# A change to a kernel

A Trainium2 kernel in raw Bass. Each change is traced through the code before it is run; then its result is given, and at the end why.

## The inputs

From the reference program:

~~~python
D_MODEL = 1024
BATCH = 1
SEQ = 256
DEPTH = 2
D_MIX = D_MODEL
SSD_WIDTH = D_MIX // 2
SSD_HEAD_DIM = 64
SSD_HEADS = SSD_WIDTH // SSD_HEAD_DIM
SSD_GROUPS = 2
SSD_STATE = 64
SSD_CONV = 4
SSD_CONV_DIM = SSD_WIDTH + 2 * SSD_GROUPS * SSD_STATE
SSD_CHUNK = 128
DT_MIN = 0.001
DT_MAX = 0.1
HGRN_WIDTH = D_MIX // 4
HGRN_HEAD_DIM = 64
HGRN_HEADS = HGRN_WIDTH // HGRN_HEAD_DIM
HGRN_CHUNK = 16
GATE_FLOOR = 1e-30
RET_WIDTH = D_MIX // 4
RET_HEAD_DIM = 64
RET_HEADS = RET_WIDTH // RET_HEAD_DIM
RET_CHUNK = 128
ROPE_BASE = 10000.0
IN_WIDTHS = (SSD_WIDTH, SSD_CONV_DIM, SSD_HEADS,
             HGRN_WIDTH, HGRN_WIDTH, HGRN_WIDTH, HGRN_WIDTH,
             RET_WIDTH, RET_WIDTH, RET_WIDTH, RET_WIDTH)
D_IN = SSD_WIDTH + SSD_CONV_DIM + SSD_HEADS + 4 * HGRN_WIDTH + 4 * RET_WIDTH
N_GROUPS = 4
EXPERTS_PER_GROUP = 8
N_EXPERTS = N_GROUPS * EXPERTS_PER_GROUP
TOP_K = 2
D_EXPERT = D_MODEL // 4
ADA_SCALE = 0.5
EPS = 1e-6
N_MIXERS = 2
N_A = (DEPTH + 1) // 2
def setup_inputs(seed=0):
    out = dict(first_inputs(seed))
    for name, value in second_inputs(seed + 1).items():
        if name != "x":
            out[name + "_2"] = value
    return out
def setup_inputs(seed=0):
    import zlib
    import numpy as np
    out = dict(_drawn_inputs(seed))
    spreads = {}
    factors = {'norm_ffn_g': 2.729,
     'conv_b': 3.522,
     'ssd_norm_g': 4.012,
     'hgrn_lower_bounds': 6.0,
     'hgrn_norm_g': 6.261,
     'b_grp': 5.473,
     'b_exp': 3.978,
     'ffn_conv_b_2': 6.947,
     'rg_conv_b_2': 4.184,
     'rg_ba_2': 51.11,
     'rg_bx_2': 21.554,
     'gla_b_alpha_2': 8.0}
    for name, (base, spread) in spreads.items():
        noise = np.random.default_rng([zlib.crc32(name.encode()), seed]).standard_normal(out[name].shape)
        drawn = base * np.exp(spread * noise) if base else spread * noise
        out[name] = jnp.asarray(drawn.astype(out[name].dtype))
    for name, factor in factors.items():
        out[name] = (out[name] * factor).astype(out[name].dtype)
    return out
~~~

## The kernel

This version passes the check below. Parts that the changes do not touch are left out, as marked.

~~~python
from contextlib import ExitStack, nullcontext
import numpy as np
import concourse.bass as bass
from concourse import mybir
F32 = mybir.dt.float32
U32 = mybir.dt.uint32
ALU = mybir.AluOpType
ACT = mybir.ActivationFunctionType
AX = mybir.AxisListType
P = 128
D = 1024
T = 256
KT = D // P
# ... lines 14 to 24 left out
RG_BLOCKS, RG_CONV, RG_C = 4, 4, 8.0
GLA_HEADS, GLA_DK, GLA_DV, GLA_RANK, GLA_TAU = 4, 128, 256, 16, 16.0
D_FF = ((8 * D // 3 + 127) // 128) * 128
FT = D_FF // P
# ... lines 29 to 53 left out
OFFSET, _at = {}, 0
for _name, _width in COLS.items():
    OFFSET[_name] = _at
# ... lines 57 to 62 stand in the diff
IN_WIDTHS = {"hf": 256, "hq": 256, "bc": 256, "dt": SSD_HEADS, "rq": 256, "xs0": 256, "rk": 256, "xs1": 256, "tok": 512,
             "hg": 256, "rg": 256, "z0": 256, "z1": 256}
CONV_AT = {"bc": 4, "xs0": 0, "xs1": 2}
# ... lines 66 to 82 left out
class Signal:
    def __init__(self, sem, places):
        self.sem, self.n, self.places = sem, 0, places
    def tick(self, *events):
        self.n += 1
        return self.mark(*events)
    def mark(self, *events):
        for event in events:
            self.places[event] = (self.sem, self.n)
# ... lines 92 to 95 left out
    def then_inc(self, sem, n):
        return self
    def wait_ge(self, sem, n):
        return self
# ... lines 100 to 112 left out
def weight_order():
    out = [("ada", 0, i) for i in range(4)]
    for l in range(DEPTH):
# ... lines 116 to 121 left out
        beside = {("in", l, "tok"): 4, ("in", l, "rg"): 5, ("in", l, "z1"): 6, ("out", l, 1): 7, ("gate_up", l, 0, 0): 8,
                  ("gate_up", l, 0, 1): 9, ("gate_up", l, 0, 2): 10, ("gate_up", l, 0, 3): 11}
        for key in main:
            if key in beside:
                out.append(("ada", l, beside[key]))
            elif key in [("gate_up", l, max(p, 1), 1) for p in MOE_ADA]:
# ... lines 128 to 135 stand in the diff
    for m in range(KT):
        out += later[8 + m:9 + m] + [("ffn_down", 0, m)]
    out += [("gla_in", 0, i) for i in (1, 0, 2, 3, 4, 5)] + [("gla_out", 0, 0), ("gla_out", 0, 1)]
# ... lines 139 to 141 left out
    def __init__(self, tensor, size, at=0):
        self.tensor, self.size, self.at = tensor, size, at
    def take(self, *shape):
        n = int(np.prod(shape))
        ap = self.tensor[:, self.at:self.at + n]
        self.at += n
        assert self.at <= self.size, self.at
        if len(shape) == 2:
            return ap.rearrange("p (a b) -> p a b", b=shape[1])
        if len(shape) == 3:
            return ap.rearrange("p (a b c) -> p a b c", b=shape[1], c=shape[2])
        return ap
class MixerSpace:
    def __init__(self, a, beside):
        take = a.take
        self.conv, self.o, self.mixed = take(6, T), take(4, T), take(4, T)
        self.silu_z, self.sig_hg, self.silu_rg = take(4, T), take(2, T), take(2, T)
        self.v_tok, self.xs_tok = take(2, 512), take(2, 512)
# ... lines 160 to 165 left out
        self.cols8, self.sq = take(4, 8), take(4, T)
        self.ra, self.rb = self.silu_z[:, 0:2, :], self.silu_z[:, 2:4, :]
        self.rs = beside[:, 0:4 * TRI].rearrange("p (n t) -> p n t", n=4)
        self.expo = beside[:, 0:4 * T].rearrange("p (n t) -> p n t", n=2)
        self.both = beside[:, 4 * T:8 * T].rearrange("p (n t) -> p n t", n=2)
class MoeSpace:
    def __init__(self, a):
        take = a.take
# ... lines 174 to 192 left out
        a.at = mark
# ... lines 194 to 196 left out
class RgSpace:
    def __init__(self, a):
        take = a.take
        self.xc, self.gate = take(KT, T), take(KT, T)
        self.r, self.i, self.decay, self.mult = take(KT, T), take(KT, T), take(KT, T), take(KT, T)
# ... lines 202 to 213 stand in the diff
class Levels:
    halves = LEVELS + [P]
    def __init__(self, tag, space, q, k, cum, heads, nt):
        self.tag, self.q, self.k, self.cum, self.heads, self.nt = tag, q, k, cum, heads, nt
        self.scores, self.expo, self.both = space.scores, space.expo, space.both
# ... lines 219 to 230 left out
        half = self.halves[n]
# ... lines 232 to 237 left out
def two_stacks_kernel(nc, weights, table, x_in, out):
    with ExitStack() as ctx:
# ... lines 240 to 243 left out
        RING_UNITS, ADA_UNITS = 8, 2
        ARENA = 17408
# ... lines 246 to 259 left out
        banks = [ctx.enter_context(nc.psum_tensor(f"bank{i}", [P, 512], F32)) for i in range(8)]
# ... lines 261 to 264 left out
        PE = Signal(sem("s_tensor"), places)
        V = Signal(sem("s_vector"), places)
        S = Signal(sem("s_scalar"), places)
# ... lines 268 to 274 left out
        def at(*event):
            if counting[0]:
                return places.get(event, (s_out, 1))
            return places[event]
# ... lines 279 to 282 left out
        owner, unit, offset, beside, counts = [None] * RING_UNITS, 0, 0, [None] * ADA_UNITS, [0, 0]
        for key in order:
# ... lines 285 to 307 left out
        def piece(key, nk):
            start, n, _ = where[number[key]]
            return ring[:, start:start + n].rearrange("p (k n) -> p k n", k=nk)
        def col(name, i=0, n=1, parts=P):
            o = OFFSET[name] + i
            return tab[0:parts, o:o + n]
        mix = MixerSpace(Arena(arena, ARENA), squares_flat)
        mo = MoeSpace(Arena(arena, ARENA))
        rg = RgSpace(Arena(arena, ARENA))
        gl = GlaSpace(Arena(arena, ARENA))
        ff = FfnSpace(Arena(arena, ARENA))
        hg_levels = [Levels(("hg", l), mix, mix.hq, mix.hk, mix.cum_f, [(n // 2, 64 * (n % 2), 64) for n in range(4)], 2)
                     for l in range(DEPTH)]
        gla_levels = Levels(("gla",), gl, gl.q, gl.k, gl.cum, [(n, 0, P) for n in range(4)], 4)
        ident, ones = col("ident", 0, P), col("ones", 0, P)
        mean_all, mean_256, mean_head = col("mean_all", 0, P), col("mean_256", 0, P), col("mean_head", 0, P)
        dt_u, dt_e, dt, cum = [mix.dts[:, n, :] for n in range(4)]
# ... lines 325 to 328 left out
        def pairs(bank):
            return bank.rearrange("p (a t) -> p a t", t=T)
# ... lines 331 to 338 left out
        ROT = {"mix": (0, 1), "rg": (0, 1, 2, 3), "gla": (0, 1, 2, 3), "ffn": (0, 1, 3, 5, 6, 7)}
        STAGES = [("mix", 0), ("moe", 0), ("mix", 1), ("moe", 1), ("rg", 0), ("ffn", 0), ("gla", 1), ("ffn", 1)]
        NORM_OF = {("mix", 0): 0, ("moe", 0): 1, ("mix", 1): 2, ("moe", 1): 3, ("rg", 0): 5, ("ffn", 0): 7,
# ... lines 342 to 347 left out
        def tensor_program(pe):
            def feature_bank(w, m0, ncols, rhs, nk, bank, *events, norm=None):
                tiles = -(-ncols // P)
                for m in range(m0, min(m0 + 2, tiles)):
                    width = min(P, ncols - m * P)
                    for k in range(nk):
                        if norm is not None and m == m0:
                            pe.wait_ge(*at("h", norm, k))
                        ins = pe.matmul(bank[0:width, (m - m0) * T:(m - m0 + 1) * T], w[:, k, m * P:m * P + width],
                                        rhs[:, k, :], start=(k == 0), stop=(k == nk - 1))
                ins.then_inc(*PE.tick(*events))
            def token_bank(w, b, bank, *events):
                for k in range(KT):
                    ins = pe.matmul(bank[:, :], h[:, k, b * P:(b + 1) * P], w[:, k, :], start=(k == 0),
                                    stop=(k == KT - 1))
                ins.then_inc(*PE.tick(*events))
# ... lines 364 to 368 left out
            def ada_sum(j, bank, banks_used=1):
                acc = ada_acc[:, 512 * (j % 2):512 * (j % 2) + 512]
                pe.wait_ge(*at("ada_scaled", j))
                if j >= banks_used:
                    pe.wait_ge(*at("ada", j - banks_used))
                for m in range(4):
                    ins = pe.matmul(bank[:, m:m + 1], acc[:, m * P:(m + 1) * P], col("one"), start=True, stop=True)
                ins.then_inc(*ADA_SUM.tick(("ada_sum", j)))
# ... lines 377 to 379 left out
            def weighted_values(bank, rows, cols, v, g384, *events):
                pe.matmul(bank[rows, cols:cols + T], v[0], g384[:, 0:T], start=True, stop=False)
                pe.matmul(bank[rows, cols + P:cols + T], v[1], g384[:, T:TRI], start=False,
                          stop=True).then_inc(*PE.tick(*events))
# ... lines 384 to 398 left out
            def in_halves(l):
                for n, u in enumerate(UNITS):
                    tokens = u in ("tok0", "tok1")
                    key = ("in", l, "tok" if tokens else u)
                    w = piece(key, KT)
                    bank = mix_bank(u)
                    pe.wait_ge(*landed(*key))
                    if n >= 2:
                        pe.wait_ge(*at("in_free", l, UNITS[n - 2]))
                    parts, width = (1, IN_WIDTHS[u]) if u == "dt" else (2, P)
                    for part in range(parts):
                        for k in range(4 * part, 4 * part + 4) if tokens else range(KT):
                            if tokens:
                                b = int(u[-1])
                                ins = pe.matmul(bank[:, :], h[:, k, b * P:(b + 1) * P], w[:, k, :], start=(k == 0),
                                                stop=(k == KT - 1))
                            else:
                                if n == 0 and part == 0:
                                    pe.wait_ge(*at("h", NORM_OF["mix", l], k))
                                ins = pe.matmul(bank[0:width, part * T:(part + 1) * T], w[:, k, part * P:part * P + width],
                                                h[:, k, :], start=(k == 0), stop=(k == KT - 1))
                        if part == parts - 1:
                            ins.then_inc(*PE.tick(("in", l, u), *[("used", *key)] * (u != "tok0")))
                        yield
# ... lines 423 to 609 left out
            def gathered_experts(l):
# ... lines 611 to 710 left out
                def down(p):
# ... lines 712 to 717 left out
                    for f in range(2):
                        for c in range(2):
                            for j in range(2):
# ... lines 721 to 723 left out
                                if f == 1 and c == 1:
                                    ins.then_inc(*DOWN.tick(("used", "down", l, 2 * p + j), ("down", l, p)))
# ... lines 726 to 734 left out
                def scatter(i, groups):
                    for j in range(2):
                        m = 2 * i + j
                        for n in groups:
                            ins = pe.matmul(moe_out(m), mo.y_group[n][:, m * P:(m + 1) * P],
                                            mo.pick_t[:, n, :], start=(n == 0 and j == 0), stop=(n == N_GROUPS - 1),
                                            skip_group_check=True)
# ... lines 742 to 780 left out
            def dense_experts(l):
# ... lines 782 to 795 left out
                for e in range(N_EXPERTS + 1):
                    if e < N_EXPERTS:
# ... lines 798 to 802 left out
                        for base, bank in ((0, banks[0]), (FE, banks[1])):
                            for m in range(2):
                                for k in range(KT):
# ... lines 806 to 810 left out
                                    if base and m == 1 and k % 2 == 1 and k < KT - 1 and e % 2 == 1:
                                        ins.then_inc(*GATE_UP.tick(("used", *key)))
# ... lines 813 to 816 left out
                            else:
                                ins.then_inc(*GATE_UP.tick(("used", *key), ("d_up", l, e)))
                    if e > 0:
# ... lines 820 to 829 left out
                        ins.then_inc(*DOWN.tick(("d_down", l, j), ("used", *key)))
                    if e % 2 == 0 and e // 2 - 1 in MOE_ADA:
                        ada_sum(12 * (l + 1) + MOE_ADA.index(e // 2 - 1), banks[2])
            def moe(l):
                settle_stage(("moe", l))
                for k in range(KT):
                    pe.wait_ge(*at("h", NORM_OF["moe", l], k))
# ... lines 837 to 872 left out
                PE.n = n0 + top
                PE.mark(("experts", l))
                norm = NORM_OF["moe", l] + 1
# ... lines 876 to 888 stand in the diff
                            g = 2 * c + half - 1
                            mean_square(norm, (2 * g, 2 * g + 1), banks[4])
                mean_square(norm, (6, 7), banks[4])
            def rglru():
                settle_stage(("rg", 0))
                u = 0
                for c in range(2):
                    key = ("rg_in", 0, 2 + c)
                    pe.wait_ge(*landed(*key))
                    for half in range(2):
# ... lines 899 to 933 stand in the diff
                settle_stage(("gla", 1))
                w_z = col("gla_w_z", 0, KT * GLA_RANK).rearrange("p (k n) -> p k n", k=KT)
                for k in range(KT):
                    pe.wait_ge(*at("h", NORM_OF["gla", 1], k))
# ... lines 938 to 940 left out
                pe.wait_ge(*at("gla_z_copy"))
                for m in range(4):
                    ins = pe.matmul(banks[5 + m // 2][:, (m % 2) * T:(m % 2 + 1) * T],
# ... lines 944 to 969 stand in the diff
                        pe.wait_ge(*at("level_factors", lv.tag, n))
# ... lines 971 to 992 stand in the diff
                settle_stage(("ffn", l))
                n = NORM_OF["ffn", l]
                ids = ROT["ffn"]
                u = 0
                for c in range(FT // 2):
                    key = ("ffn_up", l, c)
                    pe.wait_ge(*landed(*key))
                    for half in range(2):
                        if u >= 6:
                            pe.wait_ge(*at("ffn_free", l, u - 6))
                        feature_bank(piece(key, KT), 2 * half, 512, h, KT, banks[ids[u % 6]], ("ffn_up", l, u),
                                     *[("used", *key)] * half, norm=None if u else n)
# ... lines 1005 to 1016 stand in the diff
                    if l == 0 and m < 7 and m % 2 == 0:
                        ada_sum(44 + m // 2, banks[2])
# ... lines 1019 to 1036 left out
        def vector_program(vec):
            def prev():
                if V.n:
                    vec.wait_ge(*V.now())
            def tt(o, a, b, op, *events):
                prev()
                vec.tensor_tensor(o, a, b, op).then_inc(*V.tick(*events))
# ... lines 1044 to 1049 left out
            def stt(o, a, s, b, op0, op1, *events):
                prev()
                vec.scalar_tensor_tensor(out=o, in0=a, scalar=s, in1=b, op0=op0, op1=op1).then_inc(*V.tick(*events))
# ... lines 1053 to 1055 left out
            def copy(o, a, *events):
                prev()
                vec.tensor_copy(o, a).then_inc(*V.tick(*events))
# ... lines 1059 to 1067 left out
            def settle_stage(stage):
                for e in ("p", "s", "g"):
                    vec.wait_ge(*at("end", e, *before(stage)))
            def ada_scale(j, ks=range(KT)):
                name, l, i = ADA_KEYS[j]
                acc = ada_acc[:, 512 * (j % 2):512 * (j % 2) + 512]
                c_at = 8 if name == "ada_2" else 0
                if j == 0:
                    vec.wait_ge(*at("c_act"))
                if j >= 2:
                    vec.wait_ge(*at("ada_sum", j - 2))
                for k in ks:
                    key = (name, l, i, k // 4)
                    w = piece(key, 4)[:, k % 4, :]
                    if k % 4 == 0 or k == ks[0]:
                        vec.wait_ge(*landed(*key))
                    events = [("used", *key)] * (k % 4 == 3) + [("ada_scaled", j)] * (k == KT - 1)
                    if k == 0:
                        vec.tensor_scalar(acc, w, c_act[:, c_at:c_at + 1], None, ALU.mult).then_inc(*ADA.tick())
                        continue
                    vec.wait_ge(*ADA.now())
                    vec.scalar_tensor_tensor(out=acc, in0=w, scalar=c_act[:, c_at + k:c_at + k + 1], in1=acc,
                                             op0=ALU.mult, op1=ALU.add).then_inc(*ADA.tick(*events))
            def ada_bias(j, bank):
                name, l, i = ADA_KEYS[j]
                bias = col("b_ada" if name == "ada" else "b_ada_2", 48 * l + 4 * i, 4)
                vec.wait_ge(*at("ada_sum", j))
                vec.tensor_tensor(mods[:, 4 * j:4 * j + 4], bank[:, 0:4], bias, ALU.add).then_inc(*ADA.tick(("ada", j)))
# ... lines 1096 to 1109 left out
            def level_exponents(lv, n):
                half = lv.halves[n]
                cv, _, _, ev, _ = lv.views(n)
                mid = cv[:, :, half - 1:half].broadcast_to([P, lv.nt * T // (2 * half), half])
                if n >= 2:
                    vec.wait_ge(*at("level_exp", lv.tag, n - 2))
                tt(ev[:, :, 0:half], mid, cv[:, :, 0:half], ALU.subtract)
                tt(ev[:, :, half:], cv[:, :, half:], mid, ALU.subtract, ("level_diff", lv.tag, n))
            def level_factors(lv, n):
                half = lv.halves[n]
                _, qv, kv, ev, bv = lv.views(n)
                vec.wait_ge(*at("level_exp", lv.tag, n))
# ... lines 1122 to 1126 left out
            def level_place(lv, n, pair):
# ... lines 1128 to 1133 left out
                for g, members, blocks in lv.of(n):
                    vec.wait_ge(*at("level", lv.tag, n, g))
                    m0, step, count = members[0], members[1] - members[0], len(members)
                    for at_, b in enumerate(blocks):
                        cols = P if n == 7 else b * T
                        dst = lv.scores[:, m0:m0 + step * (count - 1) + 1:step, cols:cols + P]
# ... lines 1140 to 1142 left out
                        if n == 7:
                            copy(dst, data, *events)
                        else:
                            vec.wait_ge(*at("level_zero", lv.tag))
# ... lines 1147 to 1157 stand in the diff
                level_place(lv, 7, pair)
            def mixer(l):
                settle_stage(("mix", l))
# ... lines 1161 to 1164 left out
                def bias(i):
# ... lines 1166 to 1300 left out
                norm = NORM_OF["mix", l] + 1
# ... lines 1302 to 1417 left out
            def moe(l):
# ... lines 1419 to 1486 left out
                norm = NORM_OF["moe", l] + 1
# ... lines 1488 to 1491 left out
            def square_y(n, y, m, count, ready):
                vec.wait_ge(*at(*ready))
# ... lines 1494 to 1503 left out
            def rglru():
# ... lines 1505 to 1512 left out
                ts(sp[:, 8:16], sp[:, 8:16], RG_C, None, ALU.mult, None, ("rg_sp",))
                for u in range(4):
# ... lines 1515 to 1535 stand in the diff
                    tt(rg.xc[:, tiles, :], rg.gate[:, tiles, :], rg.r[:, tiles, :], ALU.mult, ("rg_gated", g))
                ada_bias(31, banks[6])
                ada_scale(32)
# ... lines 1539 to 1546 left out
            def gla():
# ... lines 1548 to 1554 left out
                stt(gl.ab[:, :, :], gl.lgt[:, :, :], -1.0, gl.lgt[:, :, :], ALU.mult, ALU.max, ("gla_abs",))
                vec.wait_ge(*at("gla_log"))
                stt(gl.lgt[:, :, :], gl.lgt[:, :, :], 0.0, gl.ab[:, :, :], ALU.min, ALU.subtract)
# ... lines 1558 to 1576 stand in the diff
                    square_y(n, y, 2 * g, 2, ("proj_copy", "gla", g))
                gated_residual(n, mod(3), y, col("norm_g_2", 5 * 8, 8), 16, 47)
                V.mark(("end", "v", "gla", 1))
            def conv_ffn(l):
                settle_stage(("ffn", l))
                ids = ROT["ffn"]
# ... lines 1583 to 1647 left out
        def scalar_program(sc):
            def prev():
                if S.n:
                    sc.wait_ge(*S.now())
            def act(o, a, func, *events, scale=1.0, bias=None):
                b = bias if bias is not None else 0.0
                if bias is None and func != ACT.Copy:
                    b = col("zero", parts=a.shape[0])
                prev()
                sc.activation(o, a, func, bias=b, scale=scale).then_inc(*S.tick(*events))
            def copy(o, a, *events):
                prev()
                sc.activation(o, a, ACT.Copy, bias=0.0, scale=1.0).then_inc(*S.tick(*events))
            def settle_stage(stage):
                for e in ("p", "v", "g"):
                    sc.wait_ge(*at("end", e, *before(stage)))
            def logs():
                sc.preload_act_table_set("natural_log_exp_and_others")
# ... lines 1666 to 1675 left out
            def square_x(n, k, count, ready):
                if ready is not None:
                    sc.wait_ge(*at(*ready))
# ... lines 1679 to 1685 left out
            def level_exp(lv):
                for n in range(8):
                    sc.wait_ge(*at("level_diff", lv.tag, n))
                    act(lv.expo[:, n % 2, :], lv.expo[:, n % 2, :], ACT.Exp, ("level_exp", lv.tag, n))
                    yield
            def mixer(l):
# ... lines 1692 to 1694 left out
                exps = level_exp(lv)
# ... lines 1696 to 1713 left out
                def decay(n):
# ... lines 1715 to 1719 left out
                    act(dec[:, T:TRI], banks[3][:, P:T], ACT.Relu, ("spread_read", l, n), scale=-1.0,
                        bias=mix.cols8[:, 1, n:n + 1])
# ... lines 1722 to 1786 left out
                norm = NORM_OF["mix", l] + 1
# ... lines 1788 to 1846 left out
            def moe(l):
# ... lines 1848 to 1861 left out
                with sc.If(flag > 0):
                    dense_experts(l)
                    sc.wait_ge(*S.now())
                    sc.sem_inc(S.sem, n0 + S_ARM - S.n)
                S.n = n0
                with sc.Else():
                    gathered_experts(l)
                    sc.wait_ge(*S.now())
                    sc.sem_inc(S.sem, n0 + S_ARM - S.n)
                S.n = n0 + S_ARM
                norm = NORM_OF["moe", l] + 1
# ... lines 1873 to 1876 left out
            def project_out(stage, y):
                logs()
                for g in range(4):
                    sc.wait_ge(*at("proj", stage, g))
                    copy(y[:, 2 * g:2 * g + 2, :], pairs(banks[g][:, :]), ("proj_copy", stage, g))
# ... lines 1882 to 1885 left out
            def rglru():
# ... lines 1887 to 1890 left out
                act(sp[:, 0:8], sp[:, 0:8], ACT.Ln, ("lam_log",), bias=col("one"))
                sc.preload_act_table(ACT.Sigmoid)
                for u in range(4):
# ... lines 1894 to 1904 stand in the diff
                for m in range(KT):
                    act(rg.decay[:, m, :], rg.r[:, m, :], ACT.Exp, scale=sp[:, m:m + 1])
                    act(rg.mult[:, m, :], rg.r[:, m, :], ACT.Tanh, ("rg_tanh",), scale=sp[:, 8 + m:9 + m])
# ... lines 1908 to 1920 left out
            def gla():
                settle_stage(("gla", 1))
                sc.wait_ge(*at("gla_abs"))
# ... lines 1924 to 1965 stand in the diff
            def conv_ffn(l):
                settle_stage(("ffn", l))
                sc.preload_act_table(ACT.Gelu_apprx_tanh)
                ids = ROT["ffn"]
                for c in range(FT // 2):
                    buf = ff.tmp[:, c % 2, :, :]
                    if c >= 2:
                        sc.wait_ge(*at("ffn_act", l, c - 2))
# ... lines 1974 to 1984 left out
                for m in range(KT):
                    sc.wait_ge(*at("ffn_down", l, m))
# ... lines 1987 to 2024 left out
        def gpsimd_program(pool):
            def prev():
                if G.n:
                    pool.wait_ge(*G.now())
            def tt(o, a, b, op, *events):
                prev()
                pool.tensor_tensor(o, a, b, op).then_inc(*G.tick(*events))
            def zero_scores(lv, *after):
                for event in after:
                    pool.wait_ge(*at(*event))
# ... lines 2035 to 2056 left out
        def sync_program(sp):
            first = OFFSET[FIRST_LATER]
            sp.dma_start(tab[:, 0:first], table[:, 0:first]).then_inc(s_table, 16)
            for k, ((start, n, off), key) in enumerate(zip(where, order)):
# ... lines 2061 to 2064 left out
                for former in reuse[k]:
                    sp.wait_ge(*at("used", *former))
# ... lines 2067 to 2081 left out
        def _(eng):
            sync_program(eng)
        @block.tensor
        def _(eng):
            tensor_program(eng)
        @block.vector
        def _(eng):
            vector_program(eng)
        @block.scalar
        def _(eng):
            scalar_program(eng)
        @block.gpsimd
        def _(eng):
# ... lines 2095 to 2112 left out
    half = HEAD // 2
# ... lines 2114 to 2154 left out
    z, xbc, dt, hq, hf, hi, hg, rq, rk, rv, rg = [np.arange(off[n], off[n + 1]) for n in range(11)]
# ... lines 2156 to 2159 left out
    def piece(name, l, n, c=0):
# ... lines 2161 to 2199 left out
    for key in order:
# ... lines 2201 to 2207 left out
~~~

## The check

Each version is built for the chip and then run in the instruction-level simulator with its race detector on. The run must end, and the outputs must be finite and agree with the reference within bounds. A version can fail by a data race, a semaphore race, a deadlock, NaN or inf, wrong values, a read of memory that it has not written, or a refusal by the build. The simulator fills memory that was never written with NaN and refuses most reads of bytes that still belong to an earlier tile.

## Change 1, to the kernel above

~~~diff
--- before.py
+++ after.py
@@ -57,6 +57,8 @@
     _at += _width
 N_COLS = _at
 UNIT = 2048
+GLA_UNITS = (1, 1, 0, 0, 2, 2, 3, 3, 4, 4, 5, 5)
+GLA_BANKS = (0, 1, 2, 3, 0, 1, 2, 3, 4, 5, 2, 3)
 ADA_NAMES = ("ada", "ada_2")
 MOE_ADA = (0, 4, 8, 12)
 UNITS = ["hf", "hq", "bc", "dt", "rq", "xs0", "rk", "xs1", "tok0", "tok1", "hg", "rg", "z0", "z1"]
@@ -128,8 +130,8 @@
                 i = MOE_ADA.index(key[2] if key[2] > 1 else 0)
                 out.append(("ada", 1, i) if l == 0 else ("ada_2", 0, i))
             out.append(key)
-    out += [("rg_in", 0, 2), ("ada_2", 0, 4), ("rg_in", 0, 3), ("rg_gates", 0, 0), ("ada_2", 0, 5), ("rg_in", 0, 0), ("ada_2", 0, 6)]
-    out += [("rg_in", 0, 1), ("ada_2", 0, 7), ("rg_out", 0, 0), ("ada_2", 0, 8), ("rg_out", 0, 1), ("ada_2", 0, 9)]
+    out += [("rg_in", 0, 2), ("rg_in", 0, 3), ("rg_gates", 0, 0), ("ada_2", 0, 4), ("rg_in", 0, 0), ("rg_in", 0, 1)]
+    out += [("ada_2", 0, i) for i in (5, 6)] + [("rg_out", 0, 0), ("rg_out", 0, 1)] + [("ada_2", 0, i) for i in (7, 8, 9)]
     later = [("ada_2", 0, 10), ("ada_2", 0, 11)] + [("ada_2", 1, i) for i in range(12)]
     for c in range(FT // 2):
         out += later[c - 3:c - 2] * (c >= 3) + [("ffn_up", 0, c)]
@@ -202,12 +204,15 @@
 class GlaSpace:
     def __init__(self, a):
         take = a.take
-        self.q, self.k, self.cum = take(4, T), take(4, T), take(4, T)
+        both = take(KT, T)
+        self.q, self.k, self.cum = both[:, 0:4, :], both[:, 4:8, :], take(4, T)
         self.v_tok, self.silu_r = take(2, D), take(KT, T)
         self.z, self.lgt, self.ones_row = take(T), take(4, T), take(T)
         self.ab = take(4, T)
         self.scores, self.expo, self.both = take(4, TRI), take(2, 4 * T), take(2, 4 * T)
-        self.sq = self.v_tok.rearrange("p a b -> p (a b)").rearrange("p (a b) -> p a b", b=T)
+        self.sq = both[:, :, :]
+        self.rs = self.ab
+        self.o = self.both.rearrange("p n t -> p (n t)").rearrange("p (a t) -> p a t", t=T)
 class FfnSpace:
     def __init__(self, a):
         self.y, self.act, self.tmp = a.take(KT, T), a.take(FT, T), a.take(2, 4, T)
@@ -876,13 +881,22 @@
                 pe.wait_ge(*at("ada", 12 * (l + 1) + 3))
                 mean_square(norm, range(KT), banks[2])
                 PE.mark(("end", "p", "moe", l))
-            def project_out(stage, name, src, norm, ada_after=()):
+            def project_out(stage, name, src, norm, ready, ada_after=()):
                 for c in range(2):
                     key = (name, 0, c)
                     pe.wait_ge(*landed(*key))
                     for half in range(2):
-                        feature_bank(piece(key, KT), 2 * half, 512, src, KT, banks[2 * c + half],
-                                     ("proj", stage, 2 * c + half), *[("used", *key)] * half)
+                        if c or half:
+                            feature_bank(piece(key, KT), 2 * half, 512, src, KT, banks[2 * c + half],
+                                         ("proj", stage, 2 * c + half), *[("used", *key)] * half)
+                        else:
+                            w = piece(key, KT)
+                            for k in range(KT):
+                                pe.wait_ge(*at(ready, k // 2))
+                                for m in range(2):
+                                    ins = pe.matmul(banks[0][:, m * T:(m + 1) * T], w[:, k, m * P:(m + 1) * P], src[:, k, :],
+                                                    start=(k == 0 and m == 0), stop=(k == KT - 1), skip_group_check=True)
+                            ins.then_inc(*PE.tick(("proj", stage, 0)))
                         if 2 * c + half in ada_after:
                             ada_sum(ada_after[2 * c + half], banks[5 + half], 2)
                         if c or half:
@@ -899,35 +913,33 @@
                         feature_bank(piece(key, KT), 2 * half, 512, h, KT, banks[u], ("rg_x", u),
                                      *[("used", *key)] * half, norm=None if u else NORM_OF["rg", 0])
                         u += 1
-                ada_sum(28, banks[5], 2)
                 key = ("rg_gates", 0, 0)
                 start, n, _ = where[number[key]]
                 gv = ring[:, start:start + n].rearrange("p (w b k n) -> p w b k n", w=2, b=RG_BLOCKS, k=2)
                 pe.wait_ge(*landed(*key))
-                pe.wait_ge(*at("rg_conv", 3))
-                for which in range(2):
-                    for b in range(RG_BLOCKS):
-                        i = 4 * which + b
-                        if which:
-                            pe.wait_ge(*at("rg_gate", b))
+                for b in range(RG_BLOCKS):
+                    pe.wait_ge(*at("rg_conv", b))
+                    for which in range(2):
+                        if which and b >= 2:
+                            pe.wait_ge(*at("rg_gate", b + 2))
+                        bank = banks[(4, 7)[b % 2] if which else b]
                         for m in range(2):
                             for k in range(2):
-                                ins = pe.matmul(banks[b][:, m * T:(m + 1) * T], gv[:, which, b, k, m * P:(m + 1) * P],
+                                ins = pe.matmul(bank[:, m * T:(m + 1) * T], gv[:, which, b, k, m * P:(m + 1) * P],
                                                 rg.xc[:, 2 * b + k, :], start=(k == 0), stop=(k == 1))
-                        ins.then_inc(*PE.tick(("rg_gates", i), ("used", *key)))
-                    ada_sum(29 + which, banks[6 - which], 2)
+                        ins.then_inc(*PE.tick(("rg_gates", 4 * which + b), ("used", *key)))
                 for c in range(2):
                     key = ("rg_in", 0, c)
                     pe.wait_ge(*landed(*key))
                     for half in range(2):
                         g = 2 * c + half
-                        pe.wait_ge(*at("rg_gate", 4 + g))
+                        pe.wait_ge(*at("rg_gate", g))
                         feature_bank(piece(key, KT), 2 * half, 512, h, KT, banks[g], ("rg_y", g),
                                      *[("used", *key)] * half)
-                        if g == 0:
-                            ada_sum(31, banks[6], 2)
-                pe.wait_ge(*at("rg_gated", 3))
-                project_out("rg", "rg_out", rg.xc, NORM_OF["rg", 0] + 1, {2: 32, 3: 33})
+                        ada_sum(28 + g, banks[5 + g % 2], 2)
+                for g in range(4):
+                    pe.wait_ge(*at("rg_gate", 4 + g))
+                project_out("rg", "rg_out", rg.xc, NORM_OF["rg", 0] + 1, "rg_gated", {2: 32, 3: 33})
                 mean_square(NORM_OF["rg", 0] + 2, range(KT), banks[7])
                 PE.mark(("end", "p", "rg", 0))
             def gla():
@@ -944,26 +956,31 @@
                                     tab[0:GLA_RANK, OFFSET["gla_w_alpha"] + m * P:OFFSET["gla_w_alpha"] + (m + 1) * P],
                                     gl.z[0:GLA_RANK, :], start=True, stop=True)
                 ins.then_inc(*PE.tick(("gla_alpha",)))
-                def in_banks():
-                    u = 0
-                    for i in (1, 0, 2, 3, 4, 5):
-                        key = ("gla_in", 0, i)
+                def in_halves():
+                    for u, i in enumerate(GLA_UNITS):
+                        if u < 0:
+                            continue
+                        key, half = ("gla_in", 0, i), u % 2
+                        w, bank = piece(key, KT), banks[GLA_BANKS[u]]
                         pe.wait_ge(*landed(*key))
-                        for half in range(2):
-                            if u >= 4:
-                                pe.wait_ge(*at("gla_free", u - 4))
-                            used = [("used", *key)] * half
-                            if i in (2, 3):
-                                token_bank(piece(key, KT), half, banks[u % 4], ("gla_in", u), *used)
-                            else:
-                                feature_bank(piece(key, KT), 2 * half, 512, h, KT, banks[u % 4], ("gla_in", u), *used)
-                            u += 1
+                        if u >= 4:
+                            pe.wait_ge(*at("gla_free", u - 4))
+                        for part in range(2):
+                            m = 2 * half + part
+                            for k in range(4 * part, 4 * part + 4) if i in (2, 3) else range(KT):
+                                if i in (2, 3):
+                                    ins = pe.matmul(bank[:, :], h[:, k, half * P:(half + 1) * P], w[:, k, :], start=(k == 0),
+                                                    stop=(k == KT - 1))
+                                else:
+                                    ins = pe.matmul(bank[:, part * T:(part + 1) * T], w[:, k, m * P:(m + 1) * P], h[:, k, :],
+                                                    start=(k == 0), stop=(k == KT - 1))
+                            if part == 1:
+                                ins.then_inc(*PE.tick(("gla_in", u), *[("used", *key)] * half))
                             yield
-                beside = in_banks()
-                for _ in range(4):
+                beside = in_halves()
+                for _ in range(2 * (4 - 0)):
                     next(beside)
                 pe.wait_ge(*at("gla_free", 3))
-                pe.wait_ge(*at("gla_lgt"))
                 lv = gla_levels
                 for n in range(-1, 8):
                     if n >= 0:
@@ -971,22 +988,29 @@
                     level_products(lv, n, (6, 7))
                     if n >= 0:
                         next(beside)
-                pe.wait_ge(*at("gla_free", 11))
+                next(beside)
+                next(beside)
                 pe.wait_ge(*at("gla_scored"))
+                for n in range(GLA_HEADS):
+                    pe.wait_ge(*at("gla_free", 4 + n))
                 for n in range(GLA_HEADS):
                     for j in range(2):
                         m = 2 * n + j
-                        weighted_values(banks[m // 2], slice(0, P), j * T,
+                        weighted_values(banks[n], slice(0, P), j * T,
                                         [gl.v_tok[:, b, m * P:(m + 1) * P] for b in range(2)], gl.scores[:, n, :],
                                         ("gla_out", m))
-                pe.wait_ge(*at("gla_sq"))
-                for m in range(GLA_HEADS):
+                next(beside)
+                next(beside)
+                for n in range(GLA_HEADS):
+                    pe.wait_ge(*at("gla_sq", n))
                     for j in range(2):
-                        ins = pe.matmul(banks[4 + m // 2][:, (m % 2) * T:(m % 2 + 1) * T], mean_256,
-                                        gl.sq[:, 2 * m + j, :], start=(j == 0), stop=(j == 1))
-                ins.then_inc(*PE.tick(("gla_ms",)))
-                pe.wait_ge(*at("gla_normed"))
-                project_out("gla", "gla_out", h, NORM_OF["gla", 1] + 1)
+                        ins = pe.matmul(banks[6 + n // 2][:, (n % 2) * T:(n % 2 + 1) * T], mean_256, gl.sq[:, 2 * n + j, :],
+                                        start=(j == 0), stop=(j == 1))
+                    if n % 2 == 1:
+                        ins.then_inc(*PE.tick(("gla_ms", n // 2)))
+                for _ in beside:
+                    pass
+                project_out("gla", "gla_out", gl.o, NORM_OF["gla", 1] + 1, "gla_normed")
                 mean_square(NORM_OF["gla", 1] + 2, range(KT), banks[7])
                 PE.mark(("end", "p", "gla", 1))
             def conv_ffn(l):
@@ -1005,12 +1029,17 @@
                         u += 1
                     if l == 0 and c > 0:
                         ada_sum(33 + c, banks[2])
-                pe.wait_ge(*at("ffn_act", l, FT // 2 - 1))
+                pe.wait_ge(*at("ffn_act", l, FT // 2 - 2))
                 for m in range(KT):
                     key = ("ffn_down", l, m)
                     pe.wait_ge(*landed(*key))
                     pe.wait_ge(*at("ffn_free", l, u - 6))
-                    feature_bank(piece(key, FT), 0, P, ff.act, FT, banks[ids[u % 6]], ("ffn_down", l, m), ("used", *key))
+                    w, bank = piece(key, FT), banks[ids[u % 6]]
+                    for k in range(FT):
+                        if m == 0 and k == FT - 2:
+                            pe.wait_ge(*at("ffn_act", l, FT // 2 - 1))
+                        ins = pe.matmul(bank[:, 0:T], w[:, k, :], ff.act[:, k, :], start=(k == 0), stop=(k == FT - 1))
+                    ins.then_inc(*PE.tick(("ffn_down", l, m), ("used", *key)))
                     u += 1
                     if m:
                         mean_square(n + 1, (m - 1,), banks[4])
@@ -1147,11 +1176,14 @@
                             prev()
                             vec.copy_predicated(dst, mask.unsqueeze(1).broadcast_to([P, count, P]), data).then_inc(
                                 *V.tick(*events))
-            def leveled_scores(lv, pair):
+            def leveled_scores(lv, pair, *factors):
                 level_exponents(lv, 0)
                 for n in range(8):
                     if n < 7:
                         level_exponents(lv, n + 1)
+                    if n == 0:
+                        for event in factors:
+                            vec.wait_ge(*at(*event))
                     level_factors(lv, n)
                     level_place(lv, n - 1, pair)
                     yield
@@ -1515,21 +1547,22 @@
                     conv_taps(pairs(banks[u]), [rg.xc[:, 2 * u + j, :] for j in range(2)],
                               lambda j, tap: col("rg_conv_w", tap * KT + 2 * u + j), RG_CONV, ("rg_first", u),
                               ("rg_conv", u))
-                    if u < 2:
-                        ada_scale(28 + u)
-                ada_scale(30)
-                ada_scale(31)
-                for j in range(28, 31):
-                    ada_bias(j, banks[5 + j % 2])
+                ada_scale(28)
+                ada_scale(29)
                 vec.wait_ge(*at("rg_tanh"))
                 tt(rg.i[:, :, :], rg.i[:, :, :], rg.xc[:, :, :], ALU.mult)
                 ts(rg.r[:, :, :], rg.mult[:, :, :], 2.0, TANH_FLOOR, ALU.mult, ALU.max, ("rg_floor",))
+                ada_bias(28, banks[5])
+                ada_scale(30)
+                ada_bias(29, banks[6])
                 vec.wait_ge(*at("rg_logs"))
                 tt(rg.mult[:, :, :], rg.r[:, :, :], rg.mult[:, :, :], ALU.subtract, ("rg_diff",))
                 vec.wait_ge(*at("rg_mult"))
                 tt(rg.i[:, :, :], rg.i[:, :, :], rg.mult[:, :, :], ALU.mult)
                 for m in range(KT):
                     scan(rg.r[:, m, :], rg.decay[:, m, :], rg.i[:, m, :])
+                ada_scale(31)
+                ada_bias(30, banks[5])
                 for g in range(4):
                     tiles = slice(2 * g, 2 * g + 2)
                     vec.wait_ge(*at("rg_gelu", g))
@@ -1558,19 +1591,20 @@
                 ts(gl.lgt[:, :, :], gl.lgt[:, :, :], 1.0 / GLA_TAU, None, ALU.mult, None)
                 for m in range(4):
                     scan(gl.cum[:, m, :], gl.ones_row, gl.lgt[:, m, :])
-                vec.wait_ge(*at("gla_free", 3))
-                for _ in leveled_scores(gla_levels, (6, 7)):
+                for _ in leveled_scores(gla_levels, (6, 7), ("gla_free", 3)):
                     pass
                 V.mark(("gla_scored",))
-                vec.wait_ge(*at("gla_copied"))
-                tt(gl.sq[:, :, :], h[:, :, :], h[:, :, :], ALU.mult, ("gla_sq",))
-                tt(h[:, :, :], h[:, :, :], gl.silu_r[:, :, :], ALU.mult)
-                vec.wait_ge(*at("gla_rstd"))
                 for n in range(GLA_HEADS):
-                    for j in range(2):
-                        m = 2 * n + j
-                        stt(h[:, m, :], h[:, m, :], col("gla_norm_g", j), gl.sq[:, n, :], ALU.mult, ALU.mult,
-                            ("gla_normed",))
+                    two = slice(2 * n, 2 * n + 2)
+                    vec.wait_ge(*at("gla_copied", n))
+                    tt(gl.sq[:, two, :], gl.o[:, two, :], gl.o[:, two, :], ALU.mult, ("gla_sq", n))
+                for n in range(GLA_HEADS):
+                    two = slice(2 * n, 2 * n + 2)
+                    vec.wait_ge(*at("gla_rstd", n // 2))
+                    for m in (2 * n, 2 * n + 1):
+                        stt(gl.o[:, m, :], gl.o[:, m, :], col("gla_norm_g", m % 2), gl.rs[:, n, :], ALU.mult, ALU.mult)
+                    vec.wait_ge(*at("gla_gate", n))
+                    tt(gl.o[:, two, :], gl.o[:, two, :], gl.silu_r[:, two, :], ALU.mult, ("gla_normed", n))
                 n = NORM_OF["gla", 1] + 1
                 y = arena[:, 0:KT * T].rearrange("p (k t) -> p k t", t=T)
                 for g in range(4):
@@ -1894,11 +1928,12 @@
                     conv_first(pairs(banks[u]), [rg.xc[:, 2 * u + j, :] for j in range(2)],
                                lambda j: col("rg_conv_w", (RG_CONV - 1) * KT + 2 * u + j),
                                lambda j: col("rg_conv_b", 2 * u + j), ("rg_x", u), ("rg_first", u))
-                for which, (dst, bias) in enumerate(((rg.r, "rg_ba"), (rg.i, "rg_bx"))):
-                    for b in range(RG_BLOCKS):
+                for b in range(RG_BLOCKS):
+                    for which, (dst, bias) in enumerate(((rg.r, "rg_ba"), (rg.i, "rg_bx"))):
+                        bank = banks[(4, 7)[b % 2] if which else b]
                         sc.wait_ge(*at("rg_gates", 4 * which + b))
                         for m in range(2):
-                            act(dst[:, 2 * b + m, :], banks[b][:, m * T:(m + 1) * T], ACT.Sigmoid,
+                            act(dst[:, 2 * b + m, :], bank[:, m * T:(m + 1) * T], ACT.Sigmoid,
                                 *[("rg_gate", 4 * which + b)] * m, bias=col(bias, 2 * b + m))
                 sc.preload_act_table(ACT.Tanh)
                 sc.wait_ge(*at("rg_sp"))
@@ -1924,42 +1959,49 @@
                 act(gl.ab[:, :, :], gl.ab[:, :, :], ACT.Exp, scale=-1.0)
                 act(gl.ab[:, :, :], gl.ab[:, :, :], ACT.Ln, ("gla_log",), bias=col("one"))
                 def evacuations():
-                    u = 0
-                    for i in (1, 0, 2, 3, 4, 5):
-                        for half in range(2):
-                            sc.wait_ge(*at("gla_in", u))
-                            bank, free = banks[u % 4], ("gla_free", u)
-                            if i == 1:
-                                copy(gl.k[:, 2 * half:2 * half + 2, :], pairs(bank[:, :]), free)
-                            elif i == 0:
-                                prev()
-                                sc.activation(gl.q[:, 2 * half:2 * half + 2, :], pairs(bank[:, :]), ACT.Copy, bias=0.0,
-                                              scale=GLA_DK ** -0.5).then_inc(*S.tick(free))
-                            elif i in (2, 3):
-                                copy(gl.v_tok[:, half, 512 * (i - 2):512 * (i - 1)], bank[:, :], free)
-                            else:
-                                m = 4 * (i - 4) + 2 * half
-                                copy(gl.silu_r[:, m:m + 2, :], pairs(bank[:, :]), free)
-                            u += 1
-                            yield
+                    for u, i in enumerate(GLA_UNITS[:8]):
+                        half = u % 2
+                        sc.wait_ge(*at("gla_in", u))
+                        bank, free = banks[GLA_BANKS[u]], ("gla_free", u)
+                        if i == 1:
+                            copy(gl.k[:, 2 * half:2 * half + 2, :], pairs(bank[:, :]), free)
+                        elif i == 0:
+                            prev()
+                            sc.activation(gl.q[:, 2 * half:2 * half + 2, :], pairs(bank[:, :]), ACT.Copy, bias=0.0,
+                                          scale=GLA_DK ** -0.5).then_inc(*S.tick(free))
+                        else:
+                            copy(gl.v_tok[:, half, 512 * (i - 2):512 * (i - 1)], bank[:, :], free)
+                        yield
+                def output_gate(u):
+                    sc.wait_ge(*at("gla_in", u))
+                    m = 2 * (u - 8)
+                    act(gl.silu_r[:, m:m + 2, :], pairs(banks[GLA_BANKS[u]][:, :]), ACT.Silu, ("gla_free", u), ("gla_gate", u - 8))
                 beside = evacuations()
+                exps = level_exp(gla_levels)
                 for _ in range(4):
                     next(beside)
-                exps = level_exp(gla_levels)
                 next(exps)
-                for n in range(8):
-                    if n < 7:
-                        next(exps)
-                    next(beside)
-                act(gl.silu_r[:, :, :], gl.silu_r[:, :, :], ACT.Silu)
-                logs()
+                next(exps)
+                for n in range(1, 7):
+                    next(exps)
+                    if n % 2:
+                        next(beside)
+                for _ in beside:
+                    pass
+                sc.preload_act_table(ACT.Silu)
                 for n in range(GLA_HEADS):
                     sc.wait_ge(*at("gla_out", 2 * n + 1))
-                    copy(h[:, 2 * n:2 * n + 2, :], pairs(banks[n][:, :]), ("gla_copied",))
-                sc.wait_ge(*at("gla_ms"))
-                for n in (0, 2):
-                    act(gl.sq[:, n:n + 2, :], pairs(banks[4 + n // 2][:, :]), ACT.Ln, bias=col("eps"))
-                act(gl.sq[:, 0:4, :], gl.sq[:, 0:4, :], ACT.Exp, ("gla_rstd",), scale=-0.5)
+                    copy(gl.o[:, 2 * n:2 * n + 2, :], pairs(banks[n][:, :]), ("gla_copied", n))
+                output_gate(8)
+                output_gate(9)
+                logs()
+                for i in range(2):
+                    sc.wait_ge(*at("gla_ms", i))
+                    act(gl.rs[:, 2 * i:2 * i + 2, :], pairs(banks[6 + i][:, :]), ACT.Ln, bias=col("eps"))
+                    act(gl.rs[:, 2 * i:2 * i + 2, :], gl.rs[:, 2 * i:2 * i + 2, :], ACT.Exp, ("gla_rstd", i), scale=-0.5)
+                sc.preload_act_table(ACT.Silu)
+                output_gate(10)
+                output_gate(11)
                 project_out("gla", arena[:, 0:KT * T].rearrange("p (k t) -> p k t", t=T))
                 residual_squares(NORM_OF["gla", 1] + 1)
                 S.mark(("end", "s", "gla", 1))
~~~

### Trace

1. Hunks in order.
 - Constants `GLA_UNITS` and `GLA_BANKS`.
 - `weight_order`: rg and ada_2 pieces reordered.
 - `GlaSpace`: q and k cut from one block, `sq` over that block, `rs` over `ab`, `o` over `both`.
 - `project_out`: waits per pair of k-tiles, with an interleaved group in bank 0.
 - `rglru` on PE: gates block by block, with banks 4 and 7 for the second gate.
 - `gla` on PE: half units, `gla_lgt` wait gone, new banks and waits.
 - `ffn`: the last `ffn_act` wait moved inside m=0.
 - `leveled_scores`: `gla_free 3` wait moved later.
 - Vector and Scalar `rglru` and `gla`: matching changes.

2. Weight order. ADA index 28 is ("ada_2",0,4). A rg piece is 8·512 = 4096 columns, two of eight units; rg_gates is 2·4·2·256 = 4096. Can the in-order loads wait in a circle? Taking units in turn, rg_in 1 reuses rg_in 2, rg_out 0 reuses rg_in 3, and rg_out 1 reuses the gates. The two ADA units hold one index, so 29 follows scale 28 and 30 follows scale 29; both scales precede `rg_tanh` on Vector. Load 31 needs scale 30, which needs sum 28, issued after rg_y 0, whose weights are ahead of load 29. No circle. The allocation lines are left out, but they compute reuse from the order.

3. ADA sums. PE issues sum 28+g after rg_y g. Sum 30 waits for `ada_scaled 30` and `ada 28`. Vector runs bias 28, scale 30, bias 29, scans, scale 31, bias 30. Does bias 29 block scale 30? No, it follows it, and sum 29 needs scale 29, not scale 30. Sum 31 needs scale 31, after the scans; those need `rg_mult`, which needs gates PE has already issued. PE reaches project_out afterwards. Banks: sums 28, 30 in 5; 29, 31 in 6; the biases name 5, 6, 5 and, unchanged, 6. Scale 32 still follows bias 31, and sum 32 waits for `ada 30`. Closed.

4. RG gates. b=0: bank 0, then bank 4. b=1: bank 1, then 7. b=2: bank 2, then bank 4 after `rg_gate 4`. b=3: bank 3, then bank 7 after `rg_gate 5`. Bank b was the convolution input, and `rg_conv b` comes after both readers. Scalar selects the same bank and waits for `rg_gates 4*which+b`. rg_y g enters bank g after `rg_gate g`. After the gates, banks 4 and 7 are reused only after all of `rg_gate 4..7`. Vector overwrites `rg.xc` only after `rg_tanh`, which follows every gate read. The last ("used") mark is b=3, which=1, the last group on PE, and matmuls complete in program order.

5. Interleaved bank 0 in `project_out`. Only k=0, m=0 has `start`. The Trainium skill's PSUM page says that it clears the bits of the whole bank over the written quadrants, so m=1, k=0 finds clear bits and overwrites columns 256–511. k=1..7 accumulate in both halves. Bank 0's old rg_y 0 was read before `rg_gated 0`. The reads of banks 1 to 3 are covered by the k=2, 4, 6 waits on later events. Values are right.

6. GLA banks at the start. Alpha occupies banks 5 and 6, and level products start at n=-1 in pair (6,7). Does removing `gla_lgt` expose bank 6? PE still waits for `gla_free 3`. Scalar gives that after `gla_abs`, a Vector result whose `prev()` follows the lgt production. The read is therefore ordered transitively. The lgt lines are left out, but `gla_abs` consumes `gl.lgt`.

7. Generator counts. Each unit yields twice. First 8 advances: u=0..3. Eight in the level loop: u=4..7. Two more: u=8 in bank 4; two after the values: u=9 in bank 5. The rest: u=10 in bank 2, u=11 in bank 3. Token parts take k 0–3 and then 4–7, with start only at k=0; feature parts take all k for m=2·half+part. Level products between the parts use banks 6 and 7. The weight pieces are used in order 1,0,2,3,4,5, so ring reuse agrees.

8. Scalar schedule: evacuations 0–3, exps 0 and 1, then exp 2, evacuation 4, exp 3, exp 4, evacuation 5, exp 5, exp 6, evacuation 6, exp 7, evacuation 7. Evacuation 4 needs PE past n=1, hence `level_factors 1`, hence exp 1: done. Evacuation 5 needs n=3, exp 3: done. Evacuation 6 needs n=5, exp 5: done. Evacuation 7 needs n=7, exp 7: done. Exp 4 needs `level_diff 4`, issued after factors 3 and place 2, both reachable. No cycle appears.

9. Late `gla_free 3` on Vector. Before it, only `expo` is written and `cum` read, both without q or k. Factors 0, the first q/k reader, follows the wait. Mixer callers pass no factors.

10. Values and gates. `weighted_values` enters banks 0–3 after `gla_free 4..7`. Unit 10 overwrites bank 2 having waited only `gla_free 6`; is the copy of gla_out finished? PE has already waited `gla_sq 0..3`, each after `gla_copied n`, so banks 2 and 3 are read. Mean groups in banks 6/7 follow `gla_scored` through `gla_sq`. Project_out's banks 2/3 follow `gla_normed 3`, after `gla_gate 2` and `3`.

11. Aliases. `gl.o` is 8T over `both`; PE's last factor read precedes gla_out, on which Scalar waits. `sq` covers q/k, whose readers end before `gla_scored`. `rs` covers `ab`: the last Vector read precedes `gla_sq`. The output y takes arena columns 0–2047, the same bytes as `sq`; PE read `sq` before proj, and `gl.o` lies elsewhere. The arena total does not grow.

12. Scalar tail and tables. Silu is preloaded before gates 8, 9; `logs()` before Ln and Exp; Silu again before 10, 11; `project_out` calls `logs()`. rs[:,2i:2i+2] takes bank 6+i, matching `gla_rstd n//2`. Gate 9 follows gla_out on PE, and gates 10/11 follow the means, which need the copies: no circle. Gate tile 2n matches unit 8+n. The norm multiplier `m % 2` matches the old j.

13. FFN. FT = 22, so k=20 is where tiles 20 and 21 start, covered by `ffn_act 10`; k<20 by event 9. The bank wait is u-6 as before. The act writer is left out; the two-tile unit follows from 11 units and 22 tiles.

14. The riskiest new access is unit 10 writing bank 2 over gla_out; the line that closes it is `pe.wait_ge(*at("gla_sq", n))`. Nothing printed fails, so the forecast is a pass, with residual doubt from omitted users of the renamed events.

Verdict before the run: it passes the check (chance of passing: 86 in 100).

### Result

The version passed the check.

## Why change 1 passed

A near version failed with a data race:

~~~text
PsumBankConflict: PSUM bank conflict (core 0): DVE READ(bank6) and the earlier PE WRITE(bank6) both use PSUM bank 6, partitions 0-31, and nothing orders them: the earlier instruction is PE instruction #3284 and engine DVE is only synchronized with PE instructions through #3274.
Prior Instruction I-9145 :  PE Matmult out=[dt.float32@bank6_set:[[512, 128], [1, 256]]] in=[dt.float32@normed_set+1280:[[2048, 128], [1, 256]], dt.float32@weight_ring_set+2560:[[20480, 128], [1, 128]]] start_tensor_calc=False stop_tensor_calc=False tile_size=(128, 128) tile_position=(0, 0) 
[cut]
~~~

From that version to this one (the hunks that bear on the fault; one other is left out):

~~~diff
--- before.py
+++ after.py
@@ -59,5 +59,5 @@
 UNIT = 2048
 GLA_UNITS = (1, 1, 0, 0, 2, 2, 3, 3, 4, 4, 5, 5)
-GLA_BANKS = (0, 1, 2, 3, 0, 1, 2, 3, 6, 7, 0, 1)
+GLA_BANKS = (0, 1, 2, 3, 0, 1, 2, 3, 4, 5, 2, 3)
 ADA_NAMES = ("ada", "ada_2")
 MOE_ADA = (0, 4, 8, 12)
@@ -205,10 +205,11 @@
     def __init__(self, a):
         take = a.take
-        self.q, self.k, self.cum = take(4, T), take(4, T), take(4, T)
+        both = take(KT, T)
+        self.q, self.k, self.cum = both[:, 0:4, :], both[:, 4:8, :], take(4, T)
         self.v_tok, self.silu_r = take(2, D), take(KT, T)
         self.z, self.lgt, self.ones_row = take(T), take(4, T), take(T)
         self.ab = take(4, T)
         self.scores, self.expo, self.both = take(4, TRI), take(2, 4 * T), take(2, 4 * T)
-        self.sq = self.v_tok.rearrange("p a b -> p (a b)").rearrange("p (a b) -> p a b", b=T)
+        self.sq = both[:, :, :]
         self.rs = self.ab
         self.o = self.both.rearrange("p n t -> p (n t)").rearrange("p (a t) -> p a t", t=T)
@@ -1004,5 +1005,5 @@
                     pe.wait_ge(*at("gla_sq", n))
                     for j in range(2):
-                        ins = pe.matmul(banks[4 + n // 2][:, (n % 2) * T:(n % 2 + 1) * T], mean_256, gl.sq[:, 2 * n + j, :],
+                        ins = pe.matmul(banks[6 + n // 2][:, (n % 2) * T:(n % 2 + 1) * T], mean_256, gl.sq[:, 2 * n + j, :],
                                         start=(j == 0), stop=(j == 1))
                     if n % 2 == 1:
@@ -1997,5 +1998,5 @@
                 for i in range(2):
                     sc.wait_ge(*at("gla_ms", i))
-                    act(gl.rs[:, 2 * i:2 * i + 2, :], pairs(banks[4 + i][:, :]), ACT.Ln, bias=col("eps"))
+                    act(gl.rs[:, 2 * i:2 * i + 2, :], pairs(banks[6 + i][:, :]), ACT.Ln, bias=col("eps"))
                     act(gl.rs[:, 2 * i:2 * i + 2, :], gl.rs[:, 2 * i:2 * i + 2, :], ACT.Exp, ("gla_rstd", i), scale=-0.5)
                 sc.preload_act_table(ACT.Silu)
~~~

The easiest break is PSUM bank reuse while level products in banks 6 and 7 await Vector reads. The near version put units 8 and 9 there. After the level loop PE issues unit 8, and the only bank wait it adds is `gla_free` 4, a Scalar event that does not cover the last `level_place` reads; the loop's own wait on `level_factors` 7 comes before places 6 and 7 on Vector.

The message fits exactly. `normed_set+1280` is `h` at k=5, and the output is the first half of bank 6. From #3274 to #3284 are ten PE instructions: likely four token matmuls finishing unit 7, then k=0..5 of unit 8. The DVE read is likely a `level_place` read of the last products; the message does not name it.

Here `GLA_BANKS` sends units 8 and 9 to banks 4 and 5. Banks 6 and 7 are next written by the means, after `pe.wait_ge(*at("gla_sq", n))`. Vector issues that square after `level_place(lv, 7, pair)`, and its `prev()` chain orders the reads. Scalar reads the same banks, `banks[6 + i]`.

The near version also aliased `gl.sq` to `v_tok`: square 0 could overwrite values that head 1's matmuls still read (not run). Here `sq` lies over q and k. The deciding rule, from the message, is that two engines' accesses to one bank and partitions must be ordered; the PSUM skill page states the same for bank and quadrant.

On a chip. No chip run of this version is shown, and a pass in the simulator leaves that open.

The trace in hindsight. Step 10 decided it: "Mean groups in banks 6/7 follow `gla_scored` through `gla_sq`". Step 11 closed the `sq` alias. Step 8 is false where it says `level_diff 4` is "issued after factors 3 and place 2": in trip n=3, `level_exponents(lv, n + 1)` runs first, so it follows factors 2 and place 1, and comes before factors 3. The absence of a cycle stands. No step traced the earlier users of bank 4 for unit 8; step 6 covers only alpha's banks 5 and 6. Steps 2, 6 and 13 rested partly on left-out lines (ring reuse, the `lgt` producer, the `act` writer); the pass settles those doubts for the simulator.

To carry over. When projection units are interleaved with score products that rotate through PSUM banks, check for each unit's new bank that its wait covers the last reader on every engine, not only the evacuation four units earlier.
